# A change to a kernel

A Trainium2 kernel in Tile. Each change is traced through the code before it is run; then its result is given, and at the end why.

## The inputs

From the reference program:

~~~python
D_MODEL = 1024
BATCH = 1
SEQ = 1024
DEPTH = 2
GRID_W = 64
CTX_LEN = 256
MIX_WIDTH = D_MODEL
N_MIXERS = 4
GROUP_WIDTH = MIX_WIDTH // N_MIXERS
HEAD_DIM = 64
RWKV_HEADS = GROUP_WIDTH // HEAD_DIM
DECAY_LORA = 64
ICLR_LORA = 64
GATE_LORA = 128
READ_COLS = GATE_LORA + GROUP_WIDTH
STATE_COLS = 2 * GROUP_WIDTH + 2 * DECAY_LORA + 2 * ICLR_LORA
RWKV_COLS = READ_COLS + STATE_COLS
POOL_WINDOWS = (2, 4, 8, 16)
POOL_GROUP_DIM = GROUP_WIDTH // len(POOL_WINDOWS)
FOURIER_GROUPS = 4
FOURIER_GROUP_DIM = GROUP_WIDTH // FOURIER_GROUPS
CONV_WIDTH = 31
N_IN = RWKV_COLS + GROUP_WIDTH + GROUP_WIDTH + 2 * GROUP_WIDTH
D_FF = -(-8 * D_MODEL // (3 * 256)) * 256
RMS_EPS = 1e-6
GN_EPS = 64e-5
LN_EPS = 1e-5
POS_BASE = 10000.0
kernel_name = 'hybrid_rwkv7_pool_fnet_conformer_dit'
~~~

The reference program's inputs, by name, type and shape:

~~~text
x: float32 [1, 1024, 1024]
c: float32 [1, 1024]
ctx: float32 [1, 256, 1024]
c_ctx: float32 [1024]
w_mod: float32 [2, 1024, 6144]
b_mod: float32 [2, 6144]
norm1_g: float32 [2, 1024]
norm2_g: float32 [2, 1024]
w_in: float32 [2, 1024, 2176]
w_out: float32 [2, 1024, 1024]
rwkv_mu_prev: float32 [2, 1152]
rwkv_mu_next: float32 [2, 1152]
rwkv_w0: float32 [2, 2, 256]
rwkv_w2: float32 [2, 2, 64, 256]
rwkv_a0: float32 [2, 2, 256]
rwkv_a2: float32 [2, 2, 64, 256]
rwkv_g2: float32 [2, 128, 256]
rwkv_k_k: float32 [2, 256]
rwkv_k_a: float32 [2, 256]
rwkv_r_k: float32 [2, 4, 64]
rwkv_gn_w: float32 [2, 256]
rwkv_gn_b: float32 [2, 256]
pool_w: float32 [2, 4, 64, 64]
pool_scale: float32 [2, 256]
fourier_w: float32 [2, 256, 256]
conv_dw_w: float32 [2, 31, 256]
conv_dw_b: float32 [2, 256]
conv_ln_g: float32 [2, 256]
conv_ln_b: float32 [2, 256]
conv_pw: float32 [2, 256, 256]
ffn_w_in: float32 [2, 1024, 5632]
ffn_w_out: float32 [2, 2816, 1024]
final_norm_g: float32 [1024]
~~~

## The kernel

This version passes the check below. Parts that the changes do not touch are left out, as marked.

~~~python
import math
from contextlib import contextmanager
import numpy as np
import concourse.bass as bass
from concourse import mybir
F32 = mybir.dt.float32
F32R = mybir.dt.float32r
AF = mybir.ActivationFunctionType
ALU = mybir.AluOpType
PSUM = bass.MemoryType.PSUM
DRAM = bass.MemoryType.DRAM
L = 2
D = 1024
T = 1024
TC = 256
NK = 8
NIN = 17
G = 256
NFF = 22
GRID_W = 64
TBS = [("x", 0, 512), ("x", 512, 512), ("c", 0, 256)]
EC = math.exp(-0.5)
PASS = 1e-3 / 2.4
GAPS = 16
MLAG = 5
CLAG = (4, 1, 2)
SIDE = 4000
SOLVE = 4
TAPS = 5
FILL = ((3.3, 1.0, 1.2), (2.6, 0.6, 1.2))
POOL_W = (2, 4, 8, 16)
CB_GL, CB_R, CB_K, CB_V, CB_W, CB_A, CB_POOL, CB_FOUR, CB_CA, CB_CB = 0, 1, 3, 5, 7, 8, 9, 11, 13, 15
PV = [("n1g", 8), ("n2g", 8), ("bmod", 48), ("mup", 9), ("mun", 9), ("w0", 4), ("a0", 4), ("kk", 2), ("ka", 2),
# ... lines 34 to 38 left out
PV_N = _o
CV = [("ident", 128), ("id64", 64), ("ones", 128), ("blk", 128), ("hs", 512), ("mask", 128), ("c64", 128), ("s64", 128), ("pinv", 2),
# ... lines 41 to 45 left out
CV_N = _o
def tile_hybrid_dit(tc, I, out, dbg=None, nlayers=L):
    nc = tc.nc
    from contextlib import ExitStack
    es = ExitStack()
    with es:
        cpool = es.enter_context(tc.tile_pool(name="cpool", bufs=1))
        big = es.enter_context(tc.tile_pool(name="big", bufs=1))
        pps = es.enter_context(tc.tile_pool(name="pps", bufs=1, space=PSUM))
        dr = es.enter_context(tc.tile_pool(name="dr", bufs=1, space=DRAM))
        K = _Kernel(tc, nc, cpool, big, pps, dr, I, out, dbg)
        K.run(nlayers)
class _Kernel:
    NB = {"t2": 73, "f2": 8, "c2": 10, "cp": 2, "m2": 4, "ps": 2, "pb": 2, "pc": 2, "pf": 2}
    NG = 6
    def __init__(s, tc, nc, cpool, big, pps, dr, I, out, dbg):
        s.tc, s.nc, s.cpool, s.big, s.pps, s.dr, s.I, s.out, s.dbg = tc, nc, cpool, big, pps, dr, I, out, dbg
        s.n = s.ngp = s.ndense = 0
    def nm(s, base):
        s.n += 1
        return f"{base}{s.n}"
    def t2(s, dt=F32, tag="t2"):
        return s.big.tile([128, 512], dt, tag=tag, name=s.nm(tag + "_"), bufs=s.NB[tag])
    def f2(s, dt=F32):
        return s.t2(dt, "f2")
    def g(s):
        return s.big.tile([128, 128], F32, tag="g", name=s.nm("g_"), bufs=s.NG)
    def ps(s, tag="ps"):
        return s.pps.tile([128, 512], F32, tag=tag, name=s.nm(tag + "_"), bufs=s.NB[tag])
    def gps(s):
        s.ngp += 1
        return s.ps(("ps", "pc", "pb")[s.ngp % 3])
    def rows(s, nrow, segs, tag="t2"):
        res = [[None, None, None] for _ in range(nrow)]
        for r in res:
            if "x" in segs:
                r[0], r[1] = s.t2(tag=tag), s.t2(tag=tag)
        if "c" in segs:
            for a in range(0, nrow, 2):
                t = s.t2(tag=tag)
                for b in range(min(2, nrow - a)):
                    res[a + b][2] = t[:, b * 256:(b + 1) * 256]
        return res
    def act_row(s, segs):
        r = [None, None, None]
        for i, (seg, o, n) in enumerate(TBS):
            if seg not in segs:
                continue
            if seg == "x":
                r[i] = (s.t2(F32R), s.t2(F32R))
            else:
                t = s.t2(F32R)
                r[i] = (t[:, 0:256], t[:, 256:512])
        return r
    def mm(s, o, l, r, start, stop):
        s.nc.tensor.matmul(o, l, r, start=start, stop=stop)
    @contextmanager
    def low(s, by=40000):
        s.tc.cur_priority += by
        yield
        s.tc.cur_priority -= by
    def dump(s, name, ap, off=0):
        if s.dbg and name in s.dbg:
            w = ap.shape[-1]
            s.nc.sync.dma_start(s.dbg[name][:, off:off + w], ap)
    def lab(s, x):
        s.label = x
        if s.dbg is not None:
            s.dbg.setdefault("_labs", []).append((s.nc.cur_bb.bb.instructions[-1].name, x))
    def consts(s):
        nc = s.nc
        s.fg = s.cpool.tile([128, 8], F32, name="fg")
        s.cc = s.cpool.tile([128, 8, 2], F32, name="cc")
        nc.sync.dma_start(s.cc, s.I["cc"])
        s.sc = s.cpool.tile([128, 8, 2], F32, name="sc")
        nc.scalar.activation(s.sc, s.cc, AF.Silu)
        s.pv = [s.cpool.tile([128, PV_N], F32, name=f"pv{l}") for l in range(L)]
        cv = s.cpool.tile([128, CV_N], F32, name="cv")
        s.C = {n: cv[:, CV_OFF[n]:CV_OFF[n] + w] for n, w in CV}
# ... lines 125 to 128 left out
        s.mod = [s.cpool.tile([128, 2, 48], F32, name=f"mod{l}") for l in range(L)]
        s.dv = []
        for l in range(L):
            d = s.cpool.tile([128, 85], F32, name=f"dv{l}")
            t = s.cpool.tile([128, 9], F32, name=f"dvt{l}")
# ... lines 134 to 136 left out
            nc.vector.tensor_scalar(d[:, 11:13], s.P(l, "kk"), -0.5, None, ALU.mult)
            for j, (n, w) in enumerate((("w0", 4), ("a0", 4), ("ka", 2))):
                nc.vector.tensor_scalar(d[:, 13 + 4 * j:13 + 4 * j + w], s.P(l, n), 0.5, None, ALU.mult)
            nc.vector.tensor_scalar(d[:, 23:85], s.P(l, "dww"), 0.5, None, ALU.mult)
            s.dv.append(d)
        s.A = [s.cpool.tile([128, 2, 2, 8], F32, name=f"A{l}") for l in range(L)]
    def P(s, l, n, j=None):
        o = PV_OFF[n]
        w = dict(PV)[n]
        return s.pv[l][:, o:o + w] if j is None else s.pv[l][:, o + j:o + j + 1]
    def mod_half(s, l, j, half):
        nc = s.nc
        s.lab("mod")
        ps = s.ps("pf")
        for k in range(8):
            w = s.t2(tag="m2")
            nc.sync.dma_start(w, s.I["wmod"][l, 2 * j + half, k // 2][:, (k % 2) * 512:(k % 2 + 1) * 512])
            s.mm(ps[0:2, :], s.sc[:, k, :], w, k == 0, k == 7)
            yield 2048 * PASS
        row = s.t2(tag="m2")
        nc.scalar.copy(row[0:2, :], ps[0:2, :])
        yield 0
        pt = s.ps("pf")
        for b in range(4):
            s.mm(pt[:, 2 * b:2 * b + 2], row[0:2, b * 128:(b + 1) * 128], s.C["ident"][0:2, 0:2], True, True)
        o = j * 8 + half * 4
        nc.vector.tensor_tensor(
            s.mod[l][:, :, o:o + 4],
            pt[:, 0:8].rearrange("p (b t) -> p t b", t=2),
            s.P(l, "bmod")[:, o:o + 4].unsqueeze(1).broadcast_to([128, 2, 4]), ALU.add)
        if j in (1, 4) and half == 1:
            ni = 0 if j == 1 else 1
            g = s.P(l, "n1g" if ni == 0 else "n2g")
            for t in range(2):
                nc.vector.scalar_tensor_tensor(s.A[l][:, t, ni, :], s.mod[l][:, t, j * 8:j * 8 + 8], 1.0, g, ALU.add, ALU.mult)
        yield 2048 * PASS
    def wsplit(s, raw):
        hi, lo = [s.f2(F32R)[:, :raw.shape[-1]] for _ in range(2)]
        s.split(raw, hi, lo)
        return hi, lo
    def wload(s, src, lo=0, hi=1024):
        r = []
        for o in range(lo, hi, 512):
            w = min(512, hi - o)
            raw = s.t2(tag="m2")[:, :w]
            s.nc.sync.dma_start(raw, src[:, o:o + w])
            hl = s.wsplit(raw)
            r += [tuple(x[:, i * 128:(i + 1) * 128] for x in hl) for i in range(w // 128)]
        return r
    def wload2(s, src, cb, f0):
        raw = s.t2(tag="m2")
        s.nc.sync.dma_start(raw.rearrange("p (c n) -> p c n", c=2),
                            src[cb:cb + 2, :, f0 * 128:f0 * 128 + 256].rearrange("c p n -> p c n"))
        hl = s.wsplit(raw)
        return [[tuple(x[:, (2 * c + i) * 128:(2 * c + i + 1) * 128] for x in hl) for i in range(2)] for c in range(2)]
    def gemm(s, ps, w, acts, n):
        last = len(acts) - 1
        for i, ((wh, wl), (ah, al)) in enumerate(zip(w, acts)):
            s.mm(ps[:, :n], wh, ah, i == 0, False)
            s.mm(ps[:, :n], wh, al, False, False)
            s.mm(ps[:, :n], wl, ah, False, i == last)
    def split(s, src, hi, lo):
        nc = s.nc
        nc.scalar.copy(hi, src)
        nc.vector.tensor_tensor(lo, src, hi.bitcast(F32), ALU.subtract)
    def rstd_g(s, parts, n, nch, epscol, heads, ptag, tiles):
        nc = s.nc
        w = n // 4
        lhs = s.C["blk"][:, 48:80] if heads else s.C["ones"][:, 0:32]
        if len(parts) > 2:
            ps = s.ps(ptag)
        for j, a in enumerate(parts):
            sq = tiles(j)
            nc.scalar.activation(sq[:, :n], a, AF.Square)
            if len(parts) > 2:
                for g in range(4):
                    s.mm(ps[32 * g:32 * g + 32, :w], lhs, sq[:, g * w:(g + 1) * w], j == 0, j == len(parts) - 1)
            elif j:
                nc.vector.tensor_tensor(acc[:, :n], acc[:, :n], sq[:, :n], ALU.add)
            else:
                acc = sq
        yield
        if len(parts) <= 2:
            ps = s.ps(ptag)
            for g in range(4):
                s.mm(ps[32 * g:32 * g + 32, :w], lhs, acc[:, g * w:(g + 1) * w], True, True)
        r = tiles(len(parts))
        nc.scalar.activation(r[:, :w], ps[:, :w], AF.Sqrt, bias=s.C["eps"][:, epscol:epscol + 1], scale=1.0 / nch)
        nc.vector.reciprocal(r[:, :w], r[:, :w])
        yield
        yield
        ps = s.ps(ptag)
        for g in range(4):
            s.mm(ps[:, g * w:(g + 1) * w], s.C["hs"][:, g * 128:(g + 1) * 128], r[:, :w], True, True)
        return ps[:, :n]
    def rstd(s, *a):
        g = s.rstd_g(*a)
        while True:
            try:
                next(g)
            except StopIteration as e:
                return e.value
    def norm_tb(s, l, ni, h, tb, act):
        nc = s.nc
        seg, _, n = TBS[tb]
        t = 0 if seg == "x" else 1
        shj = 0 if ni == 0 else 3
        r = s.rstd([h[k][tb] for k in range(NK)], n, D, 0, False, "ps", lambda j: s.t2())
        for k in range(NK):
            hi, lo = act[k][tb]
            sh = s.mod[l][:, t, shj * 8 + k:shj * 8 + k + 1]
            xn = s.t2()
            nc.vector.scalar_tensor_tensor(xn[:, :n], h[k][tb], s.A[l][:, t, ni, k:k + 1], r, ALU.mult, ALU.mult)
            nc.scalar.activation(hi, xn[:, :n], AF.Identity, bias=sh)
            nc.vector.scalar_tensor_tensor(lo, xn[:, :n], sh, hi.bitcast(F32), ALU.add, ALU.subtract)
    def shift(s, l, cb, u, o):
        nc = s.nc
        mp, mn, c0 = s.P(l, "mup", cb), s.P(l, "mun", cb), s.dv[l][:, cb:cb + 1]
        for tb, (seg, _, n) in enumerate(TBS):
            if u[tb] is None:
                continue
            nc.scalar.activation(o[tb], u[tb], AF.Identity, scale=c0)
            nc.vector.scalar_tensor_tensor(o[tb][:, 1:n], u[tb][:, 0:n - 1], mp, o[tb][:, 1:n], ALU.mult, ALU.add)
            nc.vector.scalar_tensor_tensor(o[tb][:, 0:n - 1], u[tb][:, 1:n], mn, o[tb][:, 0:n - 1], ALU.mult, ALU.add)
        if u[0] is not None:
            nc.vector.scalar_tensor_tensor(o[1][:, 0:1], u[0][:, 511:512], mp, o[1][:, 0:1], ALU.mult, ALU.add)
            nc.vector.scalar_tensor_tensor(o[0][:, 511:512], u[1][:, 0:1], mn, o[0][:, 511:512], ALU.mult, ALU.add)
    def dense(s, l, cb, acts, segs, tag="pf"):
        w = s.wload(s.I["win"][l, cb])
        s.u = u = s.rows(1, segs)[0]
        for tb, (seg, _, n) in enumerate(TBS):
            if u[tb] is None:
                continue
            ps = s.ps(tag)
            for i in range(NK):
                ah, al = acts[i][tb]
                wh, wl = w[i]
                s.mm(ps[:, :n], wh, ah, i == 0, False)
                s.mm(ps[:, :n], wh, al, False, False)
                s.mm(ps[:, :n], wl, ah, False, i == NK - 1)
                if i % 2:
                    if i == NK - 1:
                        s.nc.scalar.copy(u[tb], ps[:, :n])
                    yield n * 6 * PASS
    def spill(s, rows, dst):
        for tb, (_, o, n) in enumerate(TBS):
            if rows[tb] is not None:
                s.nc.sync.dma_start(dst[:, 512 * tb:512 * tb + n], rows[tb])
    def rest(s, l, R, acts, segs):
        nc = s.nc
        R.hc, R.pu, R.eo = [], [], {}
        for b in range(2):
            s.lab("conv1")
            yield from s.dense(l, CB_CA + b, acts, segs)
            ua = s.u
            yield from s.dense(l, CB_CB + b, acts, segs)
            for tb in range(3):
                if ua[tb] is not None:
                    nc.scalar.activation(s.u[tb], s.u[tb], AF.Tanh, scale=0.5)
                    nc.vector.scalar_tensor_tensor(ua[tb], s.u[tb], 1.0, ua[tb], ALU.add, ALU.mult)
            d = s.dr.tile([128, 1280], F32, name=s.nm("hc"))
            s.spill(ua, d)
            R.hc.append(d)
        for b in range(2):
            s.lab("pool1")
            yield from s.dense(l, CB_POOL + b, acts, segs)
            d = s.dr.tile([128, 1280], F32, name=s.nm("pu"))
            s.spill(s.u, d)
            R.pu.append(d)
        R.rest1 = True
        for b in range(2):
            s.lab("four1")
            yield from s.dense(l, CB_FOUR + b, acts, segs)
            s.four1(R, b, s.u, segs)
    BLOCKS = [("x", 0, 352), ("x", 352, 352), ("x", 704, 320), ("c", 0, 256)]
    def window(s, src, seg, o, m, halo, tag):
        n, base = (1024, 0) if seg == "x" else (256, 1024)
        w = s.t2(tag=tag)
        lo, hi = max(o - halo, 0), min(o + m + halo, n)
        a, b = lo - o + halo, hi - o + halo
        if a:
            s.nc.gpsimd.memset(w[:, 0:a], 0.0)
        if b < m + 2 * halo:
            s.nc.gpsimd.memset(w[:, b:m + 2 * halo], 0.0)
        s.nc.sync.dma_start(w[:, a:b], src[:, base + lo:base + hi])
        return w
    def conv2(s, l, R, segs, swB, ymix):
        nc = s.nc
        while not R.rest1:
            yield
        for seg, o, m in s.BLOCKS:
            if seg not in segs:
                continue
            a2 = []
            for b in range(2):
                s.lab("conv2")
                w = s.window(R.hc[b], seg, o, m, 15, "c2")
                a, g = s.t2(tag="c2")[:, :m], s.t2(tag="c2")[:, :m]
                tap = lambda j: s.dv[l][:, 23 + b * 31 + j:24 + b * 31 + j]
                nc.vector.tensor_scalar(a, w[:, 15:15 + m], tap(15), s.P(l, "dwb", b), ALU.mult, ALU.add)
                nc.scalar.activation(g, w[:, 14:14 + m], AF.Copy, scale=tap(14))
                yield
                rest = [j for j in range(31) if j not in (14, 15)]
                for q, j in enumerate(rest):
                    if q % 5 in (1, 3):
                        t_ = s.t2(tag="cp")[:, :m]
                        nc.scalar.activation(t_, w[:, j:j + m], AF.Copy, scale=tap(j))
                        nc.gpsimd.tensor_tensor(g, g, t_, ALU.add)
                    else:
                        nc.vector.scalar_tensor_tensor(a, w[:, j:j + m], tap(j), a, ALU.mult, ALU.add)
                    if q % TAPS == TAPS - 1:
                        yield
                nc.vector.tensor_tensor(a, a, g, ALU.add)
                a2.append(a)
            s.weave.start(s.conv3(l, seg, o, m, a2, swB, ymix), tail=True)
    def conv3(s, l, seg, o, m, a2, swB, ymix):
        nc = s.nc
        for _ in range(CLAG[0]):
            yield
        s.lab("conv3")
        ps = s.ps()
# ... lines 358 to 362 left out
        for _ in range(CLAG[1]):
# ... lines 364 to 369 left out
        for _ in range(CLAG[2]):
# ... lines 371 to 378 left out
    def ystore(s, k, o, y, ymix):
        s.nc.sync.dma_start(ymix[k][:, o:o + y.shape[-1]], y)
        s.dump(f"y{k}", y, o)
    def pool(s, l, R, segs, swA, ymix):
        nc = s.nc
        for b in range(2):
            for seg, o, m_ in s.BLOCKS:
                if seg not in segs:
                    continue
                s.lab("pool")
                n = 1024 if seg == "x" else 256
                W = m_ + 16
                up = s.window(R.pu[b], seg, o, m_, 8, "c2")
                a = up[:, 8:8 + m_]
                yield
                cur, tot = up, s.t2(tag="c2")
                tmp = [s.t2(tag="c2"), s.t2(tag="c2")]
                for g in range(2 * b + 2):
                    w = POOL_W[g]
                    hw = w // 2
                    p0 = 0 if g < 2 * b + 1 else 64
                    nxt = tmp[g % 2]
                    m = W - w + 1
                    nc.vector.tensor_tensor(nxt[p0:, 0:m], cur[p0:, 0:m], cur[p0:, hw:hw + m], ALU.add)
                    if g >= 2 * b:
                        q = 64 * (g - 2 * b)
                        st = 8 - hw
                        nc.vector.tensor_tensor(tot[q:q + 64, :m_], nxt[q:q + 64, st:st + m_], nxt[q:q + 64, st + 1:st + 1 + m_], ALU.add)
                    cur = nxt
                yield
                d = tmp[0]
                nc.vector.scalar_tensor_tensor(d[:, :m_], tot[:, :m_], s.C["pinv"][:, b:b + 1], a, ALU.mult, ALU.subtract)
                for e, t in ((0, 0), (1, n - 8)):
                    if not o <= t < o + m_:
                        continue
                    t -= o
                    ct = s.C["pedge"][:, (b * 2 + e) * 8:(b * 2 + e) * 8 + 8]
                    nc.vector.tensor_tensor(d[:, t:t + 8], tot[:, t:t + 8], ct, ALU.mult)
                    nc.vector.tensor_tensor(d[:, t:t + 8], d[:, t:t + 8], a[:, t:t + 8], ALU.subtract)
                yield
                yield
                ps = s.ps()
                s.mm(ps[:, :m_], swA[1][:, 256 + b * 128:256 + (b + 1) * 128], d[:, :m_], True, True)
                nc.scalar.activation(tot[:, :m_], ps[:, :m_], AF.Identity, scale=s.P(l, "psc", b))
                s.ystore(2 + b, (0 if seg == "x" else 1024) + o, tot[:, :m_], ymix)
    def four1(s, R, b, u, segs):
        nc = s.nc
        for seg in segs:
            H = 512 if seg == "x" else 128
# ... lines 428 to 433 left out
            R.eo[seg, b] = e = s.dr.tile([128, 2 * H], F32, name=s.nm("eo"))
            nc.sync.dma_start(e[:, 0:H], ev)
            nc.sync.dma_start(e[:, H:2 * H], od)
    def four2(s, R, segs, swB, ymix):
# ... lines 438 to 442 left out
            ps = s.ps("pf")
# ... lines 444 to 447 left out
        for seg in segs:
            s.lab("four2")
            n = 1024 if seg == "x" else 256
            H = n // 2
# ... lines 452 to 458 left out
            ps = s.ps("pf")
# ... lines 460 to 467 left out
            for ti in range(nt):
                ps = s.ps("pf")
# ... lines 470 to 476 left out
                yield 1.7
            altr = s.t2(tag="m2")
            nc.sync.dma_start(altr[0:1, 0:H], s.I["alt" + seg])
            ac = 0 if seg == "x" else 1
            altcol = s.C["altcol"][:, ac:ac + 1]
            ps = s.ps("pf")
            for b in range(2):
                for ti in range(nt):
                    s.mm(ps[:, b:b + 1], z[ti][:, b * 128:(b + 1) * 128], altcol, ti == 0, False)
                s.mm(ps[:, b:b + 1], zm[0:1, b * 128:(b + 1) * 128], altcol[0:1, :], False, True)
                yield 0.2 * nt + 0.2
            pm = zm[:, 256:258]
            nc.scalar.copy(pm, ps[:, 0:2])
            cs = []
            for part in range(2):
                pb = [s.ps("pf"), s.ps("pf")]
                for ti in range(nt):
                    tab = s.t2(tag="m2")
                    nc.sync.dma_start(tab[:, :H], s.I["dft" + seg][ti][:, part * H:(part + 1) * H])
                    for b in range(2):
                        s.mm(pb[b][:, :H], z[ti][:, part * 256 + b * 128:part * 256 + (b + 1) * 128], tab[:, 0:H],
                             ti == 0, part == 1 and ti == nt - 1)
                        yield H * 4 * PASS
                for b in range(2):
                    if part == 0:
                        s.mm(pb[b][:, :H], zm[0:1, b * 128:(b + 1) * 128], altr[0:1, 0:H], False, True)
                        c_ = t_()
                        nc.scalar.copy(c_[:, :H], pb[b][:, :H])
                        cs.append(c_)
                        yield H * 4 * PASS
                        continue
                    if seg == "x":
                        y0, y1 = t_(), t_()
# ... lines 510 to 520 left out
    def rwkv1(s, l, acts, segs_r, swA, ymix):
        nc = s.nc
        both = ("x", "c")
        R = _Rwkv()
        R.l, R.segs_r, R.swA, R.ymix = l, segs_r, swA, ymix
        R.store, R.rings, R.rest1 = {}, {}, False
        R.rest2 = R.sided = False
        R.rows = {n: s.dr.tile([128, 2, 1280], F32, name=s.nm("rw")) for n in ("wa", "k", "kn", "r", "v")}
        R.gl = s.dr.tile([128, 1280], F32, name=s.nm("rw"))
        def pr(cb, segs):
            for _ in s.dense(l, cb, acts, segs, "ps" if s.ndense % 2 else "pc"):
                if late and next(late[0], 0) == 0:
                    late.pop(0)
            s.ndense += 1
            o = s.rows(1, segs)[0]
            s.shift(l, cb, s.u, o)
            return o
        def knorm(b, k):
            for tb, (seg, _, n) in enumerate(TBS):
                s.lab("knorm")
                sq, r = s.t2(), s.t2()
                nc.scalar.activation(sq[:, :n], k[tb], AF.Square, scale=s.P(l, "kk", b))
                w = n // 4
                yield
# ... lines 545 to 551 left out
                yield
                yield
                yield
                ps = s.ps("pb")
                for g in range(4):
                    s.mm(ps[:, g * w:(g + 1) * w], s.C["hs"][:, g * 128:(g + 1) * 128], r[:, :w], True, True)
                nc.vector.scalar_tensor_tensor(sq[:, :n], k[tb], s.dv[l][:, 11 + b:12 + b], ps[:, :n], ALU.mult, ALU.mult)
                nc.sync.dma_start(R.rows["kn"][:, b, 512 * tb:512 * tb + n], sq[:, :n])
        late = []
        for b, cb in enumerate((CB_W, CB_A)):
            o = pr(cb, both)
            if b == 0:
                for a in o:
                    nc.scalar.activation(a, a, AF.Tanh)
            s.spill(o, R.rows["wa"][:, b, :])
        for b in range(2):
            k = pr(CB_K + b, both)
            s.spill(k, R.rows["k"][:, b, :])
            late.append(knorm(b, k))
        for b in range(2):
            s.spill(pr(CB_V + b, both), R.rows["v"][:, b, :])
        for b in range(2):
            s.spill(pr(CB_R + b, segs_r), R.rows["r"][:, b, :])
        o = pr(CB_GL, segs_r)
        for a in o:
            if a is not None:
                nc.scalar.activation(a, a, AF.Tanh, scale=0.5)
                nc.gpsimd.tensor_scalar(a, a, 0.5, 0.5, ALU.mult, ALU.add)
        s.spill(o, R.gl)
        assert not late
        R.smask = s.t2()
        nc.gpsimd.memset(R.smask, 1.0)
        nc.gpsimd.memset(R.smask.rearrange("p (c t) -> p c t", t=64)[:, :, 0:1], 0.0)
        return R
    def rwkv2(s, R, fill, side):
        hss = [("c", i) for i in range(2)] + [("x", i) for i in range(8)]
        N = len(hss)
        F = [s.stage(R, *h) for h in hss]
        W = s.weave = _Weave(s, fill)
        W.start(side, SIDE)
        for it in range(-3, N):
            while it == -1 and not R.rest2:
                W.fill(1.0)
            ch = iter(())
# ... lines 596 to 599 left out
            for g in range(GAPS):
                if g == 0:
                    if 0 <= it + 1 < N:
                        if it == -1:
                            s.states(R, F[0])
                            for h in range(2):
                                s.nc.gpsimd.memset(F[0].VS[h][64 * h:64 * h + 64, :], 0.0)
                        tb_ = W.start(s.front_b(R, F[it + 1]))
                    if 0 <= it + 2 < N:
                        tx = W.start(s.inner(R, F[it + 2]))
                    if it + 3 < N:
                        s.loads(R, F[it + 3])
                    if it >= 1 and F[it - 1].rd:
                        W.start(s.finish(R, F[it - 1]))
                if g == GAPS // 2:
                    if 0 <= it + 2 < N:
                        F[it + 2].v = s.slices(R, "v", F[it + 2], "v")
                    if it + 3 < N:
                        tp = W.start(s.prep(R, F[it + 3]))
                W.next(ch, None)
                W.step()
                W.fill(FILL[R.l][min(max(it + 2, 0), 2)])
            for _ in ch:
                pass
            for t in (tb_ if 0 <= it + 1 < N else None, tx if 0 <= it + 2 < N else None, tp if it + 3 < N else None):
                W.drain(t)
# ... lines 626 to 631 left out
    def rg(s, R, name, depth, tag="t2"):
        ring = R.rings.setdefault(name, [[], 0])
        if len(ring[0]) < depth:
            ring[0].append(s.t2(tag=tag))
        ring[1] += 1
        return ring[0][(ring[1] - 1) % depth]
    def stage(s, R, seg, i):
        F = _Rwkv()
        F.seg, F.i, F.ne = seg, i, (2 if seg == "c" else 8)
        F.e = [i, F.ne - 1 - i]
        F.off = 1024 if seg == "c" else 0
        F.rd = seg in R.segs_r
        return F
    def slices(s, R, name, F, ring):
        v = s.rg(R, ring, 1).rearrange("q (b d t) -> q b d t", b=2, d=2)
        for d in range(2):
            o = F.off + 128 * F.e[d]
            s.nc.sync.dma_start(v[:, :, d, :], R.rows[name][:, :, o:o + 128])
        return v
    def loads(s, R, F):
        F.wa, F.k, F.kn = [s.slices(R, n, F, n) for n in ("wa", "k", "kn")]
        if F.rd:
            F.r = s.slices(R, "r", F, "r")
    @staticmethod
    def nat(v, b, d, rev=True):
        return v[:, b, d, ::-1] if d and rev else v[:, b, d, :]
    def prep(s, R, F):
# ... lines 659 to 684 left out
        nc.scalar.activation(Pt, iP, AF.Exp, scale=-0.5 * EC)
        nc.scalar.activation(iP, iP, AF.Exp, scale=0.5 * EC)
        F.PC = s.big.tile([128, 8], F32, tag="pcs", name=s.nm("pcs"), bufs=5)
# ... lines 688 to 713 left out
        if rd:
# ... lines 715 to 717 left out
            R.store["k", F.seg, F.i] = s.dr.tile([128, 512], F32, name=s.nm("ks"))
# ... lines 719 to 723 left out
    def inner(s, R, F):
        nc = s.nc
        BK = F.BK
        N = 128 if F.rd else 64
        F.W = [[s.rg(R, f"W{h}{d}", 3) for d in range(2)] for h in range(2)]
        Ad = s.dr.tile([2, 2, 4, 2, 32, 32], F32, name=s.nm("Ad"))
        for d in range(2):
            for h in range(2):
# ... lines 732 to 736 left out
                W = F.W[h][d].rearrange("q (u n) -> q u n", n=128)
# ... lines 738 to 774 left out
        Td = s.dr.tile([2, 8, 2, 32, 32], F32, name=s.nm("Td"))
# ... lines 776 to 783 left out
    def states(s, R, F):
        F.VS, F.UV = [[s.rg(R, f"{n}{h}", 2) for h in range(2)] for n in ("VS", "UV")]
# ... lines 786 to 792 left out
        ps = s.ps("pb")
# ... lines 794 to 808 left out
        for _ in range(MLAG):
# ... lines 810 to 822 left out
        ps = s.ps("pb")
# ... lines 824 to 839 left out
        ps = s.ps("pb")
# ... lines 841 to 847 left out
    def chain(s, R, F, nxt):
        nc = s.nc
        own = [slice(0, 64), slice(64, 128)]
        PH = [(p, h) for p in range(2) for h in range(2)]
# ... lines 852 to 855 left out
        for c in range(2):
            wu = lambda p: (c * 2 + p) * 128
            G_ = [None, None]
# ... lines 859 to 897 left out
    def finish(s, R, F):
        nc = s.nc
        l = R.l
        lab = lambda: s.lab(f"rread.{F.seg}{F.i}")
        lab()
        key = F.seg, F.ne - 1 - F.i
        if F.i < F.ne // 2:
            R.store["y", F.seg, F.i] = s.dr.tile([128, 512], F32, name=s.nm("yb"))
            nc.sync.dma_start(R.store["y", F.seg, F.i], F.y)
            return
        y, ks = F.y, s.rg(R, "ksum", 1)
        w = [s.rg(R, "tmp", 4) for _ in range(2)]
# ... lines 910 to 926 left out
        ps = s.ps("pb")
# ... lines 928 to 933 left out
        lab()
        ps = yield from s.rstd_g([y], 512, 64, 2, True, "pb", lambda j: w[j])
        lab()
        nc.vector.tensor_tensor(y, y, ps, ALU.mult)
        for p in range(2):
            nc.scalar.activation(dp(y)[:, :, p, :], dp(y)[:, :, p, :], AF.Identity, scale=s.P(l, "gnw", p), bias=s.P(l, "gnb", p))
        ps = s.ps("pb")
        s.mm(ps, s.C["blk"], ks, True, True)
# ... lines 942 to 947 left out
        ps = s.ps("pb")
# ... lines 949 to 956 left out
            for p in range(2):
                nc.sync.dma_start(R.ymix[p][:, to:to + 128], dp(y)[:, d, p, :])
                s.dump(f"y{p}", dp(y)[:, d, p, :], to)
    def run(s, nlayers):
        nc = s.nc
        s.consts()
        h = s.rows(NK, ("x", "c"))
        pos = s.t2()
        nc.sync.dma_start(pos[:, 0:320], s.I["pos"])
        for tb, (seg, o, n) in enumerate(TBS):
            for k in range(NK):
                nc.sync.dma_start(h[k][tb], s.I["xT"][:, k, 512 * tb:512 * tb + n])
                if seg == "c":
                    continue
                hv = h[k][tb].rearrange("p (r c) -> p r c", c=GRID_W)
                if k < 4:
                    r0 = k * 16 + o // 64
                    pe = pos[:, r0:r0 + 8].unsqueeze(2).broadcast_to([128, 8, 64])
                else:
                    pe = pos[:, k * 64 - 192:k * 64 - 128].unsqueeze(1).broadcast_to([128, 8, 64])
                nc.vector.tensor_tensor(hv, hv, pe, ALU.add)
        for j in range(2):
            for half in range(2):
                for _ in s.mod_half(0, j, half):
                    pass
        acts = [s.act_row(("x", "c")) for _ in range(NK)]
        s.lab("norm1")
        for tb in range(3):
            s.norm_tb(0, 0, h, tb, acts)
        for l in range(nlayers):
            last = l == L - 1
            segs = ("x",) if last else ("x", "c")
            tbs = [tb for tb in range(3) if TBS[tb][0] in segs]
            swA, swB = [s.t2(), s.t2()], [s.t2(), s.t2()]
            for i in range(2):
                nc.sync.dma_start(swA[i], s.I["swA"][l][:, i * 512:(i + 1) * 512])
                nc.sync.dma_start(swB[i], s.I["swB"][l][:, i * 512:(i + 1) * 512])
            hd = [s.dr.tile([128, 1280], F32, name=s.nm("hd")) for _ in range(NK)]
            for tb in tbs:
                for k in range(NK):
                    n = TBS[tb][2]
                    nc.sync.dma_start(hd[k][:, 512 * tb:512 * tb + n], h[k][tb])
            ymix = [s.dr.tile([128, 1280], F32, name=s.nm("ymix")) for k in range(NK)]
            ho = [s.dr.tile([128, 1280], F32, name=s.nm("ho")) for k in range(NK)]
            with s.tc.manual_schedule(engines={mybir.EngineType.PE}):
                s.lab("rwkvproj")
                R = s.rwkv1(l, acts, segs, swA, ymix)
                def fill():
                    yield from s.rest(l, R, acts, segs)
                    R.rest2 = True
                    for j in range(2, 6):
                        for half in range(2):
                            yield from s.mod_half(l, j, half)
                    yield from s.four2(R, segs, swB, ymix)
                    late = [] if last else [(j, half) for j in range(2) for half in range(2)]
                    while not R.sided:
                        if not late:
                            yield None
                        else:
                            yield from s.mod_half(l + 1, *late.pop(0))
                    for tb in tbs[::-1]:
                        yield from s.outp(l, tb, hd, ho, ymix)
                    for a in late:
                        yield from s.mod_half(l + 1, *a)
                def side():
                    yield from s.conv2(l, R, segs, swB, ymix)
                    yield from s.pool(l, R, segs, swA, ymix)
                    while len(s.weave.tails):
                        yield
                    R.sided = True
                s.rwkv2(R, fill(), side())
            h = s.rows(NK, segs)
            acts = [[None] * 3 for _ in range(NK)]
            for tb in tbs[::-1]:
                for k in range(NK):
                    nc.sync.dma_start(h[k][tb], ho[k][:, 512 * tb:512 * tb + TBS[tb][2]])
            ws = []
            for cb in range(0, NK, 2):
                ws += s.wload2(s.I["wout"][l], cb, 0)
            for tb in tbs[::-1]:
                seg, _, n = TBS[tb]
                if seg == "x":
                    s.lab("outproj")
                    ya = []
                    for k in range(2):
                        y = s.t2()
                        nc.sync.dma_start(y, ymix[k][:, 512 * tb:512 * tb + n])
                        ya.append((s.t2(F32R), s.t2(F32R)))
                        s.split(y, *ya[k])
                    for cb in range(NK):
                        s.resid(l, 2, cb, tb, ws[cb], ya, h)
                s.lab("norm2")
                for k in range(NK):
                    acts[k][tb] = s.act_row((seg,))[tb] if seg == "c" else (s.t2(F32R), s.t2(F32R))
                s.norm_tb(l, 1, h, tb, acts)
            s.lab("ffn")
            for f0 in range(0, NFF, 2):
                hid = []
                for f in range(f0, f0 + 2):
                    wg = s.wload(s.I["ffin"][l, f])
                    sg = [None] * 3
                    for tb in tbs:
                        n = TBS[tb][2]
                        ps = s.gps()
                        s.gemm(ps, wg, [a[tb] for a in acts], n)
                        sg[tb] = s.t2()
                        nc.scalar.activation(sg[tb][:, :n], ps[:, :n], AF.Silu)
                    wu = s.wload(s.I["ffin"][l, NFF + f])
                    hr = s.act_row(segs)
                    for tb in tbs:
                        n = TBS[tb][2]
                        ps = s.gps()
                        s.gemm(ps, wu, [a[tb] for a in acts], n)
                        nc.vector.tensor_tensor(sg[tb][:, :n], ps[:, :n], sg[tb][:, :n], ALU.mult)
                        s.split(sg[tb][:, :n], *hr[tb])
                    hid.append(hr)
                if f0 + 2 < NFF:
                    for cb in range(0, NK, 2):
                        w = s.wload2(s.I["ffout"][l], cb, f0)
                        for c in range(2):
                            for tb in tbs:
                                s.resid(l, 5, cb + c, tb, w[c], [a[tb] for a in hid], h)
                else:
                    ws = []
                    for cb in range(0, NK, 2):
                        ws += s.wload2(s.I["ffout"][l], cb, f0)
                    order = [2, 0, 1] if not last else tbs
                    for tb in order:
                        s.lab("ffn")
                        for cb in range(NK):
                            s.resid(l, 5, cb, tb, ws[cb], [a[tb] for a in hid], h)
                        if not last:
                            if tb == order[0]:
                                acts = [[None] * 3 for _ in range(NK)]
                            s.lab("norm1")
                            for k in range(NK):
                                acts[k][tb] = s.act_row((TBS[tb][0],))[tb] if TBS[tb][0] == "c" else (s.t2(F32R), s.t2(F32R))
                            s.norm_tb(l + 1, 0, h, tb, acts)
                        else:
                            s.lab("final")
                            s.final(h, tb)
    def outp(s, l, tb, hi_, ho, ymix):
        nc = s.nc
        seg, _, n = TBS[tb]
        t, ks = (0, range(2, NK)) if seg == "x" else (1, range(NK))
        s.lab("outp")
        acts = []
        for k in ks:
            y = s.t2()[:, :n]
            nc.sync.dma_start(y, ymix[k][:, 512 * tb:512 * tb + n])
            if seg == "c":
                a = s.t2(F32R, "c2")
                a = a[:, 0:256], a[:, 256:512]
            else:
                a = s.t2(F32R, "c2"), s.t2(F32R, "c2" if k < 6 else "cp")
            s.split(y, *a)
            acts.append(a)
            yield 0.1
        for cb in range(NK):
            s.lab("outp")
            w = s.wload(s.I["wout"][l, cb], ks[0] * 128)
            r = s.t2()[:, :n]
            nc.sync.dma_start(r, hi_[cb][:, 512 * tb:512 * tb + n])
            ps = s.ps("pf")
            for i, ((wh, wl), (ah, al)) in enumerate(zip(w, acts)):
                s.mm(ps[:, :n], wh, ah, i == 0, False)
                s.mm(ps[:, :n], wh, al, False, False)
                s.mm(ps[:, :n], wl, ah, False, i == len(acts) - 1)
                if i == len(acts) - 1:
                    nc.vector.scalar_tensor_tensor(r, ps[:, :n], s.mod[l][:, t, 16 + cb:17 + cb], r, ALU.mult, ALU.add)
                    nc.sync.dma_start(ho[cb][:, 512 * tb:512 * tb + n], r)
                if i % 2:
                    yield n * 6 * PASS
    def final(s, h, tb):
        nc = s.nc
        r = s.rstd([h[k][tb] for k in range(NK)], 512, D, 0, False, "ps", lambda j: s.t2())
        for k in range(NK):
            y = s.t2()
            nc.vector.scalar_tensor_tensor(y, h[k][tb], s.fg[:, k:k + 1], r, ALU.mult, ALU.mult)
            nc.sync.dma_start(s.out[:, k, 512 * tb:512 * tb + 512], y)
    def resid(s, l, gj, cb, tb, w, acts, h):
        seg, _, n = TBS[tb]
        t = 0 if seg == "x" else 1
        ps = s.gps()
        s.gemm(ps, w, acts, n)
        s.nc.vector.scalar_tensor_tensor(h[cb][tb], ps[:, :n], s.mod[l][:, t, gj * 8 + cb:gj * 8 + cb + 1],
                                         h[cb][tb], ALU.mult, ALU.add)
class _Rwkv:
    pass
class _Weave:
    def __init__(s, k, fill):
        s.k, s.live, s.labs, s.prio, s.tails, s.filler, s.owed = k, [], {}, {}, [], fill, 0.0
    def next(s, g, end):
        s.k.lab(s.labs.get(g, s.k.label))
        with s.k.low(s.prio.get(g, 0)):
            r = next(g, end)
        s.labs[g] = s.k.label
        if r is end and g in s.tails:
            s.tails.remove(g)
        return r
    def start(s, g, prio=0, tail=False):
        s.live.append(g)
        if tail:
            s.tails.append(g)
        s.prio[g] = prio
        return g
    def step(s):
        for g in list(s.live):
            if s.next(g, s) is s:
                s.live.remove(g)
    def drain(s, g):
        while g in s.live:
            if s.next(g, s) is s:
                s.live.remove(g)
    def fill(s, cost):
        s.owed += cost
        while s.filler is not None and s.owed > 0:
            c = s.next(s.filler, s)
            if c is s:
                s.filler = None
            elif c is None:
                s.owed = 0.0
                break
            else:
                s.owed -= c
def _chan(a):
    a = np.asarray(a)
    c = a.shape[-1]
    return np.moveaxis(a.reshape(a.shape[:-1] + (c // 128, 128)), -1, 0)
def _const_arrays():
    cv = np.zeros((128, CV_N), np.float32)
    def put(n, a):
        cv[:, CV_OFF[n]:CV_OFF[n] + a.shape[1]] = a
# ... lines 1190 to 1213 left out
    def enc(p):
        a = np.arange(p, dtype=np.float32)[:, None] * om[None, :].astype(np.float32)
        return np.concatenate([np.sin(a), np.cos(a)], axis=-1).astype(np.float32)
    er, ec = enc(T // GRID_W), enc(GRID_W)
    pos = np.concatenate([er.T.reshape(4, 128, 16).transpose(1, 0, 2).reshape(128, 64),
                          ec.T.reshape(4, 128, 64).transpose(1, 0, 2).reshape(128, 256)], axis=1)
# ... lines 1220 to 1238 left out
    for seg, n in (("x", T), ("c", TC)):
        H = n // 2
# ... lines 1241 to 1254 left out
def _pack(i):
    i = {k: np.asarray(v) for k, v in i.items()}
    A = _const_arrays()
    xT = np.concatenate([i["x"][0].T.reshape(8, 128, T), i["ctx"][0].T.reshape(8, 128, TC)], axis=2)
    A["xT"] = xT.transpose(1, 0, 2)
    A["cc"] = np.stack([_chan(i["c"][0]), _chan(i["c_ctx"])], axis=-1)
    def wt(w):
        l, k, c = w.shape
        return w.reshape(l, k // 128, 128, c // 128, 128).transpose(0, 3, 2, 1, 4).reshape(l, c // 128, 128, k)
# ... lines 1264 to 1269 left out
    G_ = lambda n: np.moveaxis(_chan(i[n]), 1, 0)
# ... lines 1271 to 1288 left out
def kernel(**inputs):
# ... lines 1290 to 1293 left out
    arrays, I = {}, {}
    for name, a in _pack(inputs).items():
        arrays[f"in_{name}"] = a
        I[name] = nc.dram_tensor(f"in_{name}", a.shape, mybir.dt.from_np(a.dtype), kind="ExternalInput").ap()
    out = nc.dram_tensor("out_0", (128, NK, T), F32, kind="ExternalOutput").ap()
# ... lines 1299 to 1304 left out
~~~

## The check

Each version is built for the chip and then run in the instruction-level simulator with its race detector on. The run must end, and the outputs must be finite and agree with the reference within bounds. A version can fail by a data race, a semaphore race, a deadlock, NaN or inf, wrong values, a read of memory that it has not written, or a refusal by the build. The simulator fills memory that was never written with NaN and refuses most reads of bytes that still belong to an earlier tile. Tile gives a tile its slot at its first write; tiles of one tag take their slots in the order in which the code first writes them, while other ready work may be reordered; a deadlock over slots is found when the kernel is built. The race detector takes semaphore waits and drains, with what follows from them, as order. Queue order serves between TensorE's matmuls and transposes, except in the row-tile case below; on another engine it does not order a compute instruction's write after an earlier compute instruction's read, whatever the distance. It also counts as data races, when nothing orders them, two engines on one PSUM bank and 32-partition quadrant, reads included; two matmuls from different row tiles of one tiling mode into one bank and quadrant; and two Pool instructions in which different Q7 cores both read or both write the same 16 partitions, the cores being counted from each operand's start partition. A wait on an engine's compute instruction covers its earlier compute instructions. Most reads of SBUF or PSUM bytes last written under another tensor's name are refused, padding included.

## Change 1, to the kernel above

~~~diff
--- before.py
+++ after.py
@@ -144,32 +144,66 @@
         o = PV_OFF[n]
         w = dict(PV)[n]
         return s.pv[l][:, o:o + w] if j is None else s.pv[l][:, o + j:o + j + 1]
-    def mod_half(s, l, j, half):
+    def mod_tile(s, l, j, half, k, tag):
+        w = s.t2(tag=tag)
+        s.nc.sync.dma_start(w, s.I["wmod"][l, 2 * j + half, k // 2][:, (k % 2) * 512:(k % 2 + 1) * 512])
+        return w
+    def mod_done(s, l, j, half, pt, nt):
+        nc = s.nc
+        o = j * 8 + half * 4
+        nc.vector.tensor_tensor(
+            s.mod[l][:, 0:nt, o:o + 4],
+            pt[:, 0:4 * nt].rearrange("p (b t) -> p t b", t=nt),
+            s.P(l, "bmod")[:, o:o + 4].unsqueeze(1).broadcast_to([128, nt, 4]), ALU.add)
+        if j in (1, 4):
+            ni = 0 if j == 1 else 1
+            g = s.P(l, "n1g" if ni == 0 else "n2g")
+            for t in range(nt):
+                nc.vector.scalar_tensor_tensor(s.A[l][:, t, ni, half * 4:half * 4 + 4], s.mod[l][:, t, o:o + 4], 1.0,
+                                               g[:, half * 4:half * 4 + 4], ALU.add, ALU.mult)
+    def mod_pe(s, l, j, half, tag="m2"):
         nc = s.nc
         s.lab("mod")
         ps = s.ps("pf")
         for k in range(8):
-            w = s.t2(tag="m2")
-            nc.sync.dma_start(w, s.I["wmod"][l, 2 * j + half, k // 2][:, (k % 2) * 512:(k % 2 + 1) * 512])
-            s.mm(ps[0:2, :], s.sc[:, k, :], w, k == 0, k == 7)
+            s.mm(ps[0:2, :], s.sc[:, k, :], s.mod_tile(l, j, half, k, tag), k == 0, k == 7)
             yield 2048 * PASS
-        row = s.t2(tag="m2")
+        row = s.t2(tag=tag)
         nc.scalar.copy(row[0:2, :], ps[0:2, :])
         yield 0
         pt = s.ps("pf")
         for b in range(4):
             s.mm(pt[:, 2 * b:2 * b + 2], row[0:2, b * 128:(b + 1) * 128], s.C["ident"][0:2, 0:2], True, True)
-        o = j * 8 + half * 4
-        nc.vector.tensor_tensor(
-            s.mod[l][:, :, o:o + 4],
-            pt[:, 0:8].rearrange("p (b t) -> p t b", t=2),
-            s.P(l, "bmod")[:, o:o + 4].unsqueeze(1).broadcast_to([128, 2, 4]), ALU.add)
-        if j in (1, 4) and half == 1:
-            ni = 0 if j == 1 else 1
-            g = s.P(l, "n1g" if ni == 0 else "n2g")
-            for t in range(2):
-                nc.vector.scalar_tensor_tensor(s.A[l][:, t, ni, :], s.mod[l][:, t, j * 8:j * 8 + 8], 1.0, g, ALU.add, ALU.mult)
+        s.mod_done(l, j, half, pt, 2)
         yield 2048 * PASS
+    def mod_sum(s, l, j, half, dve, lag=0):
+        nc = s.nc
+        nt = 1 if l == L - 1 and j > 1 else 2
+        acc = [s.t2() for _ in range(nt)]
+        for k in range(8):
+            s.lab("mod")
+            w = s.mod_tile(l, j, half, k, "t2")
+            for t in range(nt):
+                sc = s.sc[:, k, t:t + 1]
+                if dve and k:
+                    nc.vector.scalar_tensor_tensor(acc[t], w, sc, acc[t], ALU.mult, ALU.add)
+                elif dve:
+                    nc.vector.tensor_scalar(acc[t], w, sc, None, ALU.mult)
+                elif k:
+                    x = s.t2()
+                    nc.scalar.activation(x, w, AF.Copy, scale=sc)
+                    nc.gpsimd.tensor_tensor(acc[t], acc[t], x, ALU.add)
+                else:
+                    nc.scalar.activation(acc[t], w, AF.Copy, scale=sc)
+            yield
+        for _ in range(lag):
+            yield
+        s.lab("mod")
+        pt = s.ps("pf")
+        for b in range(4):
+            for t in range(nt):
+                s.mm(pt[:, nt * b + t:nt * b + t + 1], acc[t][:, b * 128:(b + 1) * 128], s.C["ones"][:, 0:1], True, True)
+        s.mod_done(l, j, half, pt, nt)
     def wsplit(s, raw):
         hi, lo = [s.f2(F32R)[:, :raw.shape[-1]] for _ in range(2)]
         s.split(raw, hi, lo)
@@ -531,6 +565,9 @@
             for _ in s.dense(l, cb, acts, segs, "ps" if s.ndense % 2 else "pc"):
                 if late and next(late[0], 0) == 0:
                     late.pop(0)
+                for g in mods[:2]:
+                    if next(g, 0) == 0:
+                        mods.remove(g)
             s.ndense += 1
             o = s.rows(1, segs)[0]
             s.shift(l, cb, s.u, o)
@@ -558,6 +595,7 @@
                 nc.vector.scalar_tensor_tensor(sq[:, :n], k[tb], s.dv[l][:, 11 + b:12 + b], ps[:, :n], ALU.mult, ALU.mult)
                 nc.sync.dma_start(R.rows["kn"][:, b, 512 * tb:512 * tb + n], sq[:, :n])
         late = []
+        mods = [] if l else [s.mod_sum(l, j, half, half, 4) for j in range(2, 6) for half in range(2)]
         for b, cb in enumerate((CB_W, CB_A)):
             o = pr(cb, both)
             if b == 0:
@@ -578,7 +616,7 @@
                 nc.scalar.activation(a, a, AF.Tanh, scale=0.5)
                 nc.gpsimd.tensor_scalar(a, a, 0.5, 0.5, ALU.mult, ALU.add)
         s.spill(o, R.gl)
-        assert not late
+        assert not late and not mods, len(mods)
         R.smask = s.t2()
         nc.gpsimd.memset(R.smask, 1.0)
         nc.gpsimd.memset(R.smask.rearrange("p (c t) -> p c t", t=64)[:, :, 0:1], 0.0)
@@ -963,22 +1001,29 @@
         h = s.rows(NK, ("x", "c"))
         pos = s.t2()
         nc.sync.dma_start(pos[:, 0:320], s.I["pos"])
-        for tb, (seg, o, n) in enumerate(TBS):
+        def load(tb, k):
+            seg, o, n = TBS[tb]
+            nc.sync.dma_start(h[k][tb], s.I["xT"][:, k, 512 * tb:512 * tb + n])
+            if seg == "c":
+                return
+            hv = h[k][tb].rearrange("p (r c) -> p r c", c=GRID_W)
+            if k < 4:
+                r0 = k * 16 + o // 64
+                pe = pos[:, r0:r0 + 8].unsqueeze(2).broadcast_to([128, 8, 64])
+            else:
+                pe = pos[:, k * 64 - 192:k * 64 - 128].unsqueeze(1).broadcast_to([128, 8, 64])
+            nc.vector.tensor_tensor(hv, hv, pe, ALU.add)
+        mods = [s.mod_pe(0, 1, 0, "t2"), s.mod_sum(0, 1, 1, True), s.mod_pe(0, 0, 0, "t2"), s.mod_sum(0, 0, 1, False)]
+        for k in range(NK):
+            for g in mods:
+                next(g)
+            load(0, k)
+        for tb in (1, 2):
             for k in range(NK):
-                nc.sync.dma_start(h[k][tb], s.I["xT"][:, k, 512 * tb:512 * tb + n])
-                if seg == "c":
-                    continue
-                hv = h[k][tb].rearrange("p (r c) -> p r c", c=GRID_W)
-                if k < 4:
-                    r0 = k * 16 + o // 64
-                    pe = pos[:, r0:r0 + 8].unsqueeze(2).broadcast_to([128, 8, 64])
-                else:
-                    pe = pos[:, k * 64 - 192:k * 64 - 128].unsqueeze(1).broadcast_to([128, 8, 64])
-                nc.vector.tensor_tensor(hv, hv, pe, ALU.add)
-        for j in range(2):
-            for half in range(2):
-                for _ in s.mod_half(0, j, half):
-                    pass
+                load(tb, k)
+        for g in mods:
+            for _ in g:
+                pass
         acts = [s.act_row(("x", "c")) for _ in range(NK)]
         s.lab("norm1")
         for tb in range(3):
@@ -1004,20 +1049,11 @@
                 def fill():
                     yield from s.rest(l, R, acts, segs)
                     R.rest2 = True
-                    for j in range(2, 6):
-                        for half in range(2):
-                            yield from s.mod_half(l, j, half)
                     yield from s.four2(R, segs, swB, ymix)
-                    late = [] if last else [(j, half) for j in range(2) for half in range(2)]
                     while not R.sided:
-                        if not late:
-                            yield None
-                        else:
-                            yield from s.mod_half(l + 1, *late.pop(0))
+                        yield None
                     for tb in tbs[::-1]:
                         yield from s.outp(l, tb, hd, ho, ymix)
-                    for a in late:
-                        yield from s.mod_half(l + 1, *a)
                 def side():
                     yield from s.conv2(l, R, segs, swB, ymix)
                     yield from s.pool(l, R, segs, swA, ymix)
@@ -1050,7 +1086,14 @@
                     acts[k][tb] = s.act_row((seg,))[tb] if seg == "c" else (s.t2(F32R), s.t2(F32R))
                 s.norm_tb(l, 1, h, tb, acts)
             s.lab("ffn")
+            mods = [] if last else [s.mod_sum(l + 1, j, half, True) for j in range(6) for half in range(2)]
             for f0 in range(0, NFF, 2):
+                with s.low():
+                    for g in mods[:2 if f0 in (2, 4) else 1 if f0 else 0]:
+                        for _ in g:
+                            pass
+                        mods.remove(g)
+                s.lab("ffn")
                 hid = []
                 for f in range(f0, f0 + 2):
                     wg = s.wload(s.I["ffin"][l, f])
~~~

### Trace

1. Hunks in order.
- `mod_tile`: weight tile load with a chosen tag. `mod_done`: bias add into `s.mod[l][:, 0:nt]` from a "pf" tile, and `s.A` now written per half. `mod_pe`: the old path with a tag argument. `mod_sum`: new path with `nt` accumulators in "t2" on VectorE, or ScalarE plus GpSimd, then width-1 matmuls into one "pf" tile.
- `pr`: advances `mods[:2]` at every yield of `dense`.
- `rwkv1`: layer 0 builds 8 `mod_sum` generators (j 2..5, `dve=half`, lag 4); the assert is extended.
- `run` start: four generators interleaved with `load(0, k)`; two `mod_pe` each hold a "pf" tile.
- `fill`: all `mod_half` calls removed.
- FFN: 12 `mod_sum(l + 1, ...)` generators drained at the head of `f0` trips, under `s.low()`.

2. Value of `mod_sum`. Old: `ps[t, n] = sum_k sum_p sc[p,k,t] * w[p,n]`, then transposed to `pt[m, 2b+t]`. New: `acc[t][p,n] = sum_k w[p,n] * sc[p,k,t]`, then the matmul `acc[t][:, b*128:(b+1)*128].T @ ones[:, 0:1]` gives `pt[m, nt*b+t]`, the sum over p. The column `nt*b+t` matches `"p (b t) -> p t b", t=nt`. `ones` serves already as the summing operand in `rstd_g`; its construction in `_const_arrays` is left out. The two forms agree up to rounding order.

3. Written-bits. Each of the 8 (or 4) matmuls has `True, True` and a column of its own. By the Trainium skill, "PSUM — Partial Sum Buffer", a first matmul clears the bits of the bank but not the data, so columns 0..7 survive and nothing accumulates. All use 128 rows, a single row tile, so TensorE order suffices. `mod_done` reads `pt[:, 0:4*nt]`, exactly the written columns.

4. Operands. `scalar_tensor_tensor(acc, w, sc, acc, ...)` has two SBUF inputs and a pointer scalar, all from partition 0. `activation(x, w, AF.Copy, scale=sc)` takes a [128,1] SBUF pointer. `gpsimd.tensor_tensor(acc, acc, x)` touches only SBUF over 128 partitions, so each Q7 core stays on its own 16; the chain on `acc[t]` is a tracked dependency. `mod_done` has one PSUM input. The fp32 matmul is 128x128 by 128x1. Each is legal for its engine.

5. Who writes `mod` and `A` before each read? Layer 0, j 0 and 1: drained by `for g in mods: for _ in g` before `norm_tb(0, 0, ...)`; j=1 halves write `A[0][:, t, 0, 0:4]` and `4:8`. Layer 0, j 2..5: inside `rwkv1`, before `outp` reads `16 + cb`. Layer 1, j 0..5: in the FFN of layer 0. With `nt = 1` for l=1, j>1, `mod[1][:, 1, 16:48]` and `A[1][:, 1, 1, :]` stay unwritten. Does any line read them? In the last layer `segs = ("x",)`, `tbs = [0, 1]`, so `outp`, `resid` and `norm_tb(l, 1, ...)` use t=0. `norm_tb(1, 0, h, 2, ...)` uses t=1 with `shj = 0` and `ni = 0`, from j 0 and 1, where nt=2. No unwritten column is read.

6. FFN count. `f0` runs 0, 2, ..., 20. f0=0 drains 0; f0=2 and 4 drain 2 each; f0=6..20 is 8 trips of 1. Total 12, equal to the list. `mods[:n]` is a copy, so `remove` is safe. The generator at f0=20 is j=5, half 1; j 0 and 1 finish at f0=4, long before `norm_tb(l + 1, 0, ...)`.

7. The assert in `rwkv1`. `dense` yields 4 times per block, 12 per call in layer 0; there are 2+2+2+2+1 = 9 calls, 108 steps. A generator has 8+4 = 12 yields and ends on the 13th `next`. Pairs end at steps 13, 26, 39, 52, below 108. Its yields are `None`, and `None == 0` is false, so none is dropped early. Layer 1 has an empty list.

8. "pf" slots (2) at the start. Code order of first writes: `ps` of `mod_pe(0,1,0)` (P1) and `ps` of `mod_pe(0,0,0)` (P2) at k=0. Both slots are held through k=7. The drain runs generator 0 first: `scalar.copy(row, ps)` is the last use of P1, so its `pt` (P3) takes that slot. `mod_done` ends P3; generator 1's `pt` (P4) follows P3. Generator 2 copies P2, which depends only on its own matmuls and a "t2" `row`; P5 and P6 follow. Every waiting tile waits on a release coded earlier. In `rwkv1` and the FFN a `pt` is written and read without a yield, and no other printed line holds "pf" there: `pr` uses "ps"/"pc", `gps` uses "ps", "pc", "pb".

9. "t2" slots (73) at the start. `h` 16+4 = 20, `pos` 1, accumulators 4, plus weight tiles and `x` that die within their trip. After the drain come `acts`, 8 x 5 = 40. Far from the limit while the generators run.

10. "t2" in `rwkv1`, layer 0. `acts` 40, `swA`/`swB` 4. `h` is last read by `norm_tb` and the `hd` spills, both coded earlier, so its 20 slots come free. Accumulators 4, `u` 3, `o` 3, a held `k` 3 with the next `k` 3, `knorm` 2, `w` and `x` 2 to 3. The sum is about 44+4+6+6+2+3 = 65, under 73. The generators end at step 52, in the fifth call.

11. "t2" in the FFN of layer 0, the tightest place. At the head of a trip: `h` 20 and `acts` 40 are live, 60. `hid` of the earlier trip (10) has all its readers coded earlier. The generator needs 2 accumulators and 1 weight tile, 63 to 73 at worst. Are `swA`/`swB` live? Their readers sit in the mixer phase. Could the lowered priority close a cycle? Tiles of one tag are first written in code order, so `sg` of this trip gets a slot only after `acc` and all eight `w` have theirs. Their release needs VectorE work, the small matmuls and a free "pf" slot, none of which depends on later FFN tiles. The body's own peak, 60 + `sg` 3 + `hr` 10 = 73, equals the constant; if `acc` is still held, later tiles wait for the matmuls, which are ready once "pf" and VectorE allow. No cycle forms from the printed lines.

12. Manual TensorE order in `rwkv1`. The small matmuls are coded 5 steps after the last accumulate and depend on DMA, VectorE, ScalarE and GpSimd work coded earlier; that work needs only "t2" slots, counted in step 10. `knorm` uses "pb", a different bank.

13. Removed blocks. `fill` loses yields only; `while not R.sided: yield None` remains and `_Weave.fill` handles `None`. `four2` now starts earlier relative to the side work; `R.eo` is written in `rest`, which precedes it. Parts of `four2`, `chain`, `prep` and `rwkv2` are left out, so their slot use under the earlier start cannot be counted. No tag is new, so space is unchanged.

14. Forecast. No certain fault appears. The possible ones rank: a slot deadlock on "t2" (steps 11 and 13), then a read of unwritten `mod[1][:, 1, 16:48]`. The riskiest new access is the latter, closed by `segs = ("x",) if last`, with `nt = 1 if l == L - 1 and j > 1 else 2` keeping j 0 and 1 whole. The version is expected to pass.

Verdict before the run: it passes the check (chance of passing: 72 in 100).

### Result

The version passed the check.

## Why change 1 passed

A near version read memory that it had not written, or went out of bounds:

~~~text
RuntimeError: Attempt to read data for sbuf tensor mod1_79 (id: 13) accessed memory that's uninitialized
~~~

From that version to this one:

~~~diff
--- before.py
+++ after.py
@@ -1090,5 +1090,5 @@
             for f0 in range(0, NFF, 2):
                 with s.low():
-                    for g in mods[:2 if f0 == 2 else 1 if f0 else 0]:
+                    for g in mods[:2 if f0 in (2, 4) else 1 if f0 else 0]:
                         for _ in g:
                             pass
~~~

The easiest place to break was the count of `mod_sum(l + 1, j, half, True)` generators drained in the FFN of layer 0. The list holds 6 x 2 = 12, and nothing after the `f0` loop drains what is left. With `mods[:2 if f0 in (2, 4) else 1 if f0 else 0]`, `range(0, NFF, 2)` gives 0 at f0=0, 2 each at f0=2 and 4, and 1 on each of the eight trips 6..20: 12 in all.

The near version has `2 if f0 == 2`: 0 + 2 + 9 = 11. The last generator, j=5 with half 1, never runs, so `mod_done` never writes `s.mod[1][:, 0:1, 44:48]` (`o = j * 8 + half * 4` = 44). The message names `mod1_79`, the tile of `name=f"mod{l}"` for l=1. It does not name the reader; that is likely `s.resid(l, 5, cb + c, ...)` in layer 1, reading `gj * 8 + cb` = 44 at cb=4.

The rule comes from the code and the check: every column of `s.mod` that is read here needs an earlier write, and a generator writes nothing until it is advanced. The columns left unwritten by `nt = 1` (t=1, j>1) are not read, since the last layer has `segs = ("x",)`. Behaviour on a chip: not run.

The trace in hindsight. Step 6 decided it: 0 + 2 + 2 + 8 = 12 generators, the count the near version misses by one. Step 14 ranked the `nt = 1` columns as the riskiest read and did not name this count. Step 13 is false in saying that `fill` loses yields only: the removed `mod_half` calls also held weight loads, matmuls, "m2" and "pf" tiles and the writes into `s.mod` and `s.A`, which steps 5 to 7 follow to their new places. Step 2 rested on `ones` in the left-out `_const_arrays`; step 10 used approximate slot sums and the partly left-out `knorm`; step 13 left `four2`, `chain`, `prep` and `rwkv2` uncounted. The result settles, for build and simulator, the "t2" deadlock doubt of steps 11 and 13 and the unwritten `mod[1][:, 1, 16:48]` doubt.

To carry over. When a list of generators is drained a few per trip of another loop, with no drain or assert after the loop, add the per-trip counts over the real range and compare the sum with the list's length; a generator never advanced leaves its output columns unwritten.
